# A change to a kernel

A Trainium2 kernel in raw Bass. Each change is traced through the code before it is run; then its result is given, and at the end why.

## The inputs

From the reference program:

~~~python
D_MODEL = 1024
BATCH = 1
SEQ = 256
DEPTH = 2
CHUNK = 64
Q_BLOCK = 128
ROPE_THETA = 500000.0
NORM_EPS = 1e-6
N_MIXERS = 2
DA_HEADS = 8
DA_HEAD_DIM = D_MODEL // (2 * DA_HEADS)
DA_ROT = DA_HEAD_DIM // 4
MLA_HEADS = 16
MLA_Q_RANK = 384
MLA_KV_RANK = 256
MLA_NOPE = 64
MLA_ROPE = 32
MLA_V = 64
FFN_HIDDEN = 2816
CONV_WIDTH = 3
N_DA_LAYERS = (DEPTH + N_MIXERS - 1) // N_MIXERS
N_MLA_LAYERS = DEPTH // N_MIXERS
N_CONV_LAYERS = (DEPTH + N_MIXERS - 1) // N_MIXERS
N_ATTN_LAYERS = DEPTH // N_MIXERS
N_HEADS = 16
N_KV_HEADS = 4
HEAD_DIM = D_MODEL // N_HEADS
GROUP = N_HEADS // N_KV_HEADS
WINDOW = 128
BLOCK = 128
NEG_INF = -1e30
N_BUCKETS = 32
MAX_DISTANCE = 128
PEER_HEADS = 8
N_KEYS = 128
N_EXPERTS = N_KEYS * N_KEYS
PEER_TOPK = 16
QUERY_DIM = 256
SUB_DIM = QUERY_DIM // 2
PEER_CHUNK = 128
RMS_EPS = 1e-6
_drawn_inputs = setup_inputs
def setup_inputs(seed=0):
    out = dict(first_inputs(seed))
    for name, value in second_inputs(seed + 1).items():
        if name != "x":
            out[name + "_2"] = value
    return out
def setup_inputs(seed=0):
    import zlib
    import numpy as np
    out = dict(_drawn_inputs(seed))
    spreads = {}
    factors = {'attn_norm_g': 2.85,
     'ffn_norm_g': 4.421,
     'da_subln_g': 4.836,
     'mla_q_norm_g': 8.0,
     'mla_kv_norm_g': 8.0,
     'ffn_conv_b': 4.578,
     'final_norm_g': 4.127,
     'attn_norm_g_2': 8.0,
     'attn_sink_2': 8.0,
     'rel_bias_2': 8.0,
     'ffn_norm_g_2': 8.0,
     'peer_w_q_2': 3.814,
     'peer_subkeys_2': 3.816,
     'peer_u_2': 4.225,
     'peer_v_2': 3.794,
     'final_norm_g_2': 2.879}
    for name, (base, spread) in spreads.items():
        noise = np.random.default_rng([zlib.crc32(name.encode()), seed]).standard_normal(out[name].shape)
        drawn = base * np.exp(spread * noise) if base else spread * noise
        out[name] = __import__('jax').numpy.asarray(drawn.astype(out[name].dtype))
    for name, factor in factors.items():
        out[name] = (out[name] * factor).astype(out[name].dtype)
    return out
~~~

## The kernel

This version passes the check below. Parts that the changes do not touch are left out, as marked.

~~~python
from contextlib import ExitStack
import numpy as np
import concourse.bass as bass
from concourse import mybir
ALU = mybir.AluOpType
ACT = mybir.ActivationFunctionType
AX = mybir.AxisListType
F32 = mybir.dt.float32
F32R = mybir.dt.float32r
U32 = mybir.dt.uint32
P = 128
T = 256
TT = T // P
D = 1024
KD = D // P
EPS = 1e-6
FFN = 2816
FT = FFN // P
DA_H, DA_DH, DA_ROT = 8, 64, 16
LAMBDA_INIT = 0.8 - 0.6 * float(np.exp(-0.3 * 0))
MLA_H, MLA_QR, MLA_KR, MLA_NOPE, MLA_ROPE, MLA_V = 16, 384, 256, 64, 32, 64
MLA_DQK = MLA_NOPE + MLA_ROPE
MLA_IN = MLA_QR + MLA_KR + MLA_ROPE
GQA_H, GQA_KV, GQA_DH = 16, 4, 64
# ... lines 25 to 28 left out
BLK = 1024
RING = 4
def rope_tables(rot):
    inv = (np.float32(500000.0) ** (-np.arange(0, rot, 2, dtype=np.float32) / np.float32(rot))).astype(np.float32)
    ang = np.arange(T, dtype=np.float32)[:, None] * inv[None]
    return np.cos(ang).astype(np.float32), np.sin(ang).astype(np.float32)
def shape_constants():
# ... lines 36 to 40 left out
    parts = [ident, anti, iota, np.zeros((P, P), np.float32), chunk]
# ... lines 42 to 58 left out
C_IDENT, C_ANTI, C_IOTA, C_MASK = 0, P, 2 * P, 3 * P
C_DCOS = 5 * P
C_DSIN = C_DCOS + TT * DA_ROT // 2
C_MCOS = C_DSIN + TT * DA_ROT // 2
C_MSIN = C_MCOS + TT * MLA_ROPE // 2
C_ALL = C_MSIN + TT * MLA_ROPE // 2
# ... lines 65 to 84 left out
def program(nc, I, consts, hot, out):
# ... lines 86 to 126 left out
        B = plan[f"peer{layer}"][0]
        return B + i if i < LEAD else B + 2 * i - 1
    def v_block(layer, i):
        B = plan[f"peer{layer}"][0] + LEAD
# ... lines 131 to 133 left out
    with ExitStack() as ctx:
# ... lines 135 to 157 left out
        con = sb("con", [P, C_ALL])
# ... lines 159 to 166 left out
        small = sb("small", [P, 256])
# ... lines 168 to 170 left out
        PS = ctx.enter_context(nc.psum_tensor("PS", [P, 8, 512], F32))
        dtab = nc.dram_tensor("rel_bias_table", [GQA_H, 512], F32, kind="Internal").ap()
        def view(start, *dims):
            n = 1
            for d in dims:
                n *= d
            a = arena[:, start:start + n]
            if len(dims) == 1:
                return a
            names = "abcd"[:len(dims)]
            return a.rearrange("p (" + " ".join(names) + ") -> p " + " ".join(names),
                               **{k: d for k, d in zip(names[1:], dims[1:])})
# ... lines 183 to 185 left out
        mask = con[:, C_MASK:C_MASK + 2 * P]
# ... lines 187 to 196 left out
        def S(name):
            if name not in sems:
                sems[name] = ctx.enter_context(nc.semaphore(name))
            return sems[name]
# ... lines 201 to 216 left out
        lam_sum = small[:, 0:2]
        lamt = small[:, 240:248]
        neg_lam = small[:, 4:5]
        ss = small[:, 8:16]
        rstd = small[:, 16:24]
# ... lines 222 to 233 stand in the diff
        minus1 = small[:, 6:7]
        class Att:
            pass
        da = Att()
        da.name, da.nsub, da.nheads, da.e = "da", 2 * DA_H, DA_H, 2 * DA_DH
        da.scale = DA_DH ** -0.5
        da.nqt, da.nkt, da.rows = DA_H, DA_H, P
# ... lines 241 to 247 stand in the diff
        da.place = lambda s: (s // 2, s // 2, s % 2)
        da.sq = view(19968, TT, D)
        da.hb, da.otmp = view(22528, 4, 384), view(24064, TT, P)
        da.tmp = view(21504, 2, TT, 32, DA_ROT // 2)
        mla = Att()
        mla.name, mla.nsub, mla.nheads, mla.e = "mla", MLA_H, MLA_H, MLA_V
        mla.scale = MLA_DQK ** -0.5
# ... lines 255 to 267 stand in the diff
        mla.tmp = view(23872, 2, TT, MLA_H, MLA_ROPE // 2)
        mla.kpe = view(23872 + 1024, TT, MLA_ROPE)
        mla.ktmp = view(23872 + 1100, 2, TT, MLA_ROPE // 2)
        gqa = Att()
        gqa.name, gqa.nsub, gqa.nheads, gqa.e = "gqa", GQA_H, GQA_H, GQA_DH
        gqa.scale = GQA_DH ** -0.5
        gqa.nqt, gqa.nkt, gqa.rows = GQA_H // 2, GQA_KV, P
        gqkv = view(0, TT, (GQA_H + 2 * GQA_KV) * GQA_DH)
# ... lines 276 to 289 stand in the diff
        for a in (da, mla):
            a.segs = [(0, 0, P), (1, P, T)]
            a.blocks = [(0, 0, 0), (1, 0, P), (1, 1, T)]
        gqa.segs = [(0, 0, T), (1, T, T)]
        gqa.blocks = [(0, 0, 0), (0, 1, P), (1, 0, T), (1, 1, T + P)]
# ... lines 295 to 302 stand in the diff
        skT = view(14336, 16, P)
        sv = view(16384, TT, 16, TOPK)
# ... lines 305 to 335 left out
        aux_at, aux_bank = {}, {}
# ... lines 337 to 339 left out
        def _(pe):
            aux_free = []
            acc_free = {}
            bank_free = {}
# ... lines 344 to 363 left out
            def rows_group(B, G0, per, ncol, k0=0, ex=0):
                pair = 2 * (G0 % 2)
                kc, last = k0, k0 + sum(per) - 1
# ... lines 367 to 448 left out
            def turn(name, src):
                base, kcs = xt[name]
                for j in range((kcs + 1) // 2):
                    ks = [k for k in (2 * j, 2 * j + 1) if k < kcs]
# ... lines 453 to 469 left out
            def attention(a, groups):
# ... lines 471 to 491 left out
                def scores(s):
                    qt, kt, c2 = a.place(s)
                    b = aux((nm, "s", s), [(am, 2 * s + 2)], bank())
                    pe.wait_ge(aq, qt + 1)
                    pe.wait_ge(ak, len(a.kT) * (kt + 1))
# ... lines 497 to 506 left out
                def values(s):
                    pe.wait_ge(ap, s + 1)
                    h = s // 2 if a is da else s
                    if a is da and s % 2 == 0 and h >= 2:
# ... lines 511 to 526 stand in the diff
                    for t in range(TT):
                        i = pe.matmul(PS[:, b, t * T:(t + 1) * T], anti,
                                      gqkv[:, t, (GQA_H + GQA_KV) * GQA_DH:(GQA_H + 2 * GQA_KV) * GQA_DH], start=True, stop=True)
                    i.then_inc(aux_full, 1)
                for s in range(a.nsub + 5):
# ... lines 532 to 535 left out
                    if 0 <= s - 3 < a.nsub:
                        turn_weights(s - 3)
                    if s == 5:
                        for g in groups:
# ... lines 540 to 550 stand in the diff
                gelu_made, a_made = S("gelu_made"), S("a_made")
                h0 = (P - LEAD) * layer - LEAD
                def hidden(i, ex=0, exa=0):
# ... lines 554 to 729 left out
            rows_linear("mla_uq", [([2, 1], 512, 0)] * 3)
            rows_linear("mla_ukv", [([2], 512, 3)] * 4)
# ... lines 732 to 738 stand in the diff
            wide("mla_wo", xh, xl, KD)
            ffn(1, "n3")
# ... lines 741 to 748 left out
            for layer in range(2):
                if layer:
                    norm("n6")
                    rows_linear("gqa_qkv", [([2] * 4, 512, 0)] * 3)
# ... lines 753 to 759 stand in the diff
                    wide("gqa_wo", xh, xl, KD)
                norm("n7" if layer else "n5")
# ... lines 762 to 764 left out
        def _(act):
            cp = nc.scalar
            def split(B, size=BLK, ex=0):
                s = B % RING
                act.wait_ge(raw_in[s], landed[B] + 4 * ex)
                if B >= RING:
                    act.wait_ge(split_used, B - RING + 1 + ex)
                cp.activation(hi[:, s, 0:size], raw[:, s, 0:size], ACT.Copy).then_inc(hi_made, 1)
# ... lines 773 to 787 left out
            def norm(name, gain=None):
# ... lines 789 to 791 left out
                def scale(t):
                    act.wait_ge(S("rstd_made"), 2 * i + t + 1)
                    cp.activation(XS[:, t, 512:D], X[:, t, 512:D], ACT.Copy, scale=rstd[:, t:t + 1]).then_inc(xs_made, 1)
                def root(t):
                    act.wait_ge(ms_made, 2 * i + t + 1)
                    cp.activation(ss[:, 6 + t:7 + t], ss[:, 4 + t:5 + t], ACT.Sqrt).then_inc(rt_made, 1)
# ... lines 798 to 816 left out
            def rows_copy(name, g, G0, size, dst, bank_ex=0, ex=0):
                cp.copy(dst(0), PS[:, 2 * (G0 % 2), 0:size]).then_inc(S("copied_act"), 1)
            def attention(a):
                nm = a.name
                w_all = P * len(a.blocks)
                def soft(s):
# ... lines 823 to 829 left out
                    for t, c, w in a.segs:
                        cp.activation(a.S[:, s, c:c + w], a.S[:, s, c:c + w], ACT.Tanh, scale=-1.0,
                                      bias=nmax[:, s, t:t + 1]).then_inc(S(f"{nm}_tanh_made"), 1)
                def probs(s):
                    act.wait_ge(aux_full, aux_at[(nm, "p", s)])
                    if s >= a.ring:
                        act.wait_ge(S(f"{nm}_values_made"), s - a.ring + 1)
                    cp.activation(a.PT[:, s % a.ring, 0:w_all], PS[:, aux_bank[(nm, "p", s)], 0:w_all], ACT.Square,
# ... lines 838 to 844 stand in the diff
                        if j < a.nkt:
                            act.wait_ge(S(f"{nm}_kT_made"), len(a.kT) * (j + 1))
                        cp.activation(a.qT[0:a.rows, j, :], PS[0:a.rows, aux_bank[(nm, "qk", j)], 0:T], ACT.Copy,
# ... lines 848 to 852 left out
                    if a is da and s % 2 == 0 and 0 <= s - 8 < a.nsub:
                        h = (s - 8) // 2
                        act.wait_ge(S("da_o_read"), 2 * h + 2)
                        for t in range(TT):
                            cp.activation(da.sq[:, t, h * a.e:(h + 1) * a.e], da.O[:, t, h * a.e:(h + 1) * a.e], ACT.Square,
                                          accum_out=sst[:, t * DA_H + h:t * DA_H + h + 1]).then_inc(S("da_sq_made"), 1)
                    if a is gqa and s == a.nsub:
                        act.wait_ge(S("sink_diff"), 1)
                        cp.activation(sink_e, sink_e, ACT.Tanh).then_inc(S("sink_tanh"), 1)
                    if a is gqa and s == a.nsub + 1:
                        act.wait_ge(S("sink_recip"), 1)
                        cp.activation(sink_e, sink_e, ACT.Square, scale=2.0, bias=minus1).then_inc(S("sink_exp"), 1)
                splits_to(plan[f"{nm}_wo"][0] + AHEAD)
                if a is da:
                    act.wait_ge(S("da_ms_made"), 1)
                    cp.activation(rst_root, sst, ACT.Sqrt).then_inc(S("da_rt_made"), 1)
# ... lines 869 to 874 left out
            act.dma_start(dtab, dsb[0:GQA_H, :]).then_inc(S("table_out"), 16)
            B, G0 = plan["da_qkv"]
# ... lines 877 to 883 stand in the diff
                    for b in range(4):
                        split(B + 4 * (g + 1) + b, BLK, it * 8)
                    qkv_copy(g, it)
# ... lines 887 to 895 left out
            def ffn(layer, nm, gain):
# ... lines 897 to 900 left out
                def conv_a(g, it=0):
                    act.wait_ge(split_used, B + 4 * g + 4 + it * 8)
                    for n in range(4):
                        col = (2 * g + n if n < 2 else FT + 2 * g + n - 2) + it * 4
                        cp.activation(cbuf[:, g % 2, n, :], PS[:, 2 * ((G0 + g) % 2) + n // 2, (n % 2) * T:(n % 2 + 1) * T],
                                      ACT.Identity, scale=pT[:, bass.ds(W + 4 * FT + col, 1)],
                                      bias=pT[:, bass.ds(W + 6 * FT + col, 1)]).then_inc(S("conv_a"), 1)
# ... lines 908 to 935 left out
            def rows_linear(name, groups, dst):
# ... lines 937 to 943 left out
                def copy(g):
                    act.wait_ge(split_used, ends[g])
                    o = dst(0, g)
                    ps = PS[:, 2 * ((G0 + g) % 2), 0:groups[g][1]]
                    cp.copy(o, ps if len(o.shape) == 2 else ps.rearrange("p (a b) -> p a b", b=o.shape[2])).then_inc(S("copied_act"), 1)
# ... lines 949 to 955 left out
            act.wait_ge(S("copied_dve"), tcopies["mla_in"] + 2)
            act.wait_ge(S("copied_act"), tcopies["mla_in"] + 2)
# ... lines 958 to 963 left out
            cp.activation(sst[:, 4:8], sst[:, 0:4], ACT.Sqrt).then_inc(S("mla_rt"), 1)
# ... lines 965 to 970 left out
            for g in range(4):
                if g < 3:
# ... lines 973 to 979 stand in the diff
            splits_to(plan["mla_wo"][0] + 8 + 2)
            ffn(1, "n3", G_FFN + KD)
# ... lines 982 to 985 left out
            for g in range(6):
                if g < 5:
                    splits_to(B + 4 * g + 8)
                if g < 2:
                    act.wait_ge(split_used, B + 4 * g + 4)
                    p = 2 * ((G0 + g) % 2)
                    cp.copy(cvC[:, 4 * g:4 * g + 4, :].rearrange("p (a c) b -> p a (c b)", a=2), PS[:, p:p + 2, :]).then_inc(S("mix_read"), 1)
# ... lines 993 to 997 left out
                else:
                    act.wait_ge(S("mix_y"), g - 3)
                    k = 4 * (g - 4)
                    cp.copy(actH[:, k:k + 4, :], cvY[:, g - 4, :, :]).then_inc(S("mix_hi"), 1)
            splits_to(plan["cout"][0] + 8 + 2)
            def routing(layer):
# ... lines 1004 to 1021 left out
                def lead(j):
                    act.wait_ge(split_used, u_block(layer, j) + 1)
                    cp.activation(lead_row(layer, j), PS[:, j % 4, 0:T], ACT.Gelu).then_inc(S("lead_gelu"), 1)
# ... lines 1025 to 1027 left out
                cp.activation(tv, tv, ACT.Tanh, scale=0.25).then_inc(S("weights_tanh"), 1)
# ... lines 1029 to 1031 left out
                cp.activation(tv, tv, ACT.Square, scale=2.0, bias=minus1).then_inc(S("weights_exp"), 1)
# ... lines 1033 to 1035 left out
                def batch(b):
                    act.wait_ge(aux_full, n0 + b + 1)
                    src = PS[:, 4 + (n0 + b) % 4, :].rearrange("p (t i) -> p t i", t=4)
                    dst = G[:, :, 4 * b:4 * b + 4].rearrange("p i t -> p t i")
                    cp.copy(dst, src).then_inc(S("dense_read"), 1)
# ... lines 1041 to 1045 left out
            def peer(layer):
# ... lines 1047 to 1050 left out
                def gelu(i, exa=0):
                    act.wait_ge(split_used, u_block(layer, i) + 1 + 2 * exa)
                    act.wait_ge(S("a_made"), a0 + i - 1 + exa)
                    cp.activation(gl[:, i % 2, :], PS[:, 6 + i % 2, 0:T], ACT.Gelu).then_inc(S("gelu_made"), 1)
                def lead_high(i, ex=0):
# ... lines 1056 to 1059 left out
                    cp.activation(Ah[:, i % 2, :], g, ACT.Copy).then_inc(S("lead_high"), 1)
# ... lines 1061 to 1082 left out
            norm("n5", G_FFN2)
            act.dma_start(skT, I["peer_subkeys_2"][0]).then_inc(S("keys_in"), 16)
            routing(0)
# ... lines 1086 to 1096 stand in the diff
            norm("n7", G_FFN2 + KD)
            act.dma_start(skT, I["peer_subkeys_2"][1]).then_inc(S("keys_in"), 16)
            routing(1)
# ... lines 1100 to 1106 left out
        def _(dve):
# ... lines 1108 to 1110 left out
            def link(ins):
                chain[0] += 1
                ins.then_inc(step, 1)
                dve.wait_ge(step, chain[0])
            def last(instructions):
                for ins in instructions:
                    chain[0] += 1
                    ins.then_inc(step, 1)
                dve.wait_ge(step, chain[0])
            def split(B, size=BLK, ex=0):
                s = B % RING
                dve.wait_ge(hi_made, made(B) + ex)
                V.tensor_tensor(lo[:, s, 0:size], raw[:, s, 0:size], hi[:, s, 0:size].bitcast(F32),
                                ALU.subtract).then_inc(lo_made, 1)
# ... lines 1125 to 1151 left out
            def turned(name, gain):
                base, kcs = xt[name]
                for k in range(kcs):
                    b = 4 + (aux_at[(name, k // 2)] - 1) % 4
                    dve.wait_ge(xt_hi, base + min(k - k % 2 + 2, kcs))
                    src = PS[:, b, (k % 2) * T:(k % 2 + 1) * T]
# ... lines 1158 to 1164 left out
            def mean(name, t):
                i, adds, j = norms[name]
                dve.wait_ge(sq_made, 4 * i + 2 * t + 2)
                V.tensor_scalar(ss[:, 4 + t:5 + t], ss[:, 2 * t:2 * t + 1], ss[:, 2 * t + 1:2 * t + 2], EPS, ALU.add,
                                ALU.add).then_inc(ms_made, 1)
# ... lines 1170 to 1191 left out
            def add_x(name, B_end, then, gain):
                _, G0 = plan[name]
                for q, (t, w) in enumerate(quarters):
# ... lines 1195 to 1201 left out
                    V.tensor_tensor(X[:, t, w], X[:, t, w], PS[:, 2 * ((G0 + q % 2) % 2) + t, :], ALU.add).then_inc(x_new, 1)
# ... lines 1203 to 1213 left out
            def rope(x1, x2, cos, sin, t1, t2, o1=None, o2=None):
                last([V.tensor_tensor(t1, x1, sin, ALU.mult), V.tensor_tensor(t2, x2, sin, ALU.mult)])
                o1, o2 = (x1 if o1 is None else o1), (x2 if o2 is None else o2)
# ... lines 1217 to 1234 stand in the diff
                    dve.wait_ge(S(f"{nm}_tanh_made"), 2 * s + 2)
                    dve.wait_ge(S(f"{nm}_comp_made"), s + 1)
                    e = a.S[:, s, 0:cols]
                    V.scalar_tensor_tensor(e, e, -1.0, a.hb[:, s % 4, 0:cols], ALU.add, ALU.mult).then_inc(S(f"{nm}_newton"), 1)
                def finish(s):
                    dve.wait_ge(S(f"{nm}_newton"), s + 1)
                    e = a.S[:, s, 0:cols]
# ... lines 1242 to 1253 stand in the diff
                        if j < a.nkt:
                            dve.wait_ge(aux_full, aux_at[(nm, "qk", j)])
                            n = a.rows // len(a.kT)
                            for c in range(len(a.kT)):
                                V.tensor_copy(a.kT[c][c * n:(c + 1) * n, j, :],
                                              PS[c * n:(c + 1) * n, aux_bank[(nm, "qk", j)], T:2 * T]).then_inc(S(f"{nm}_kT_made"), 1)
# ... lines 1260 to 1263 left out
                    if 0 <= s - 2 < a.nsub:
                        finish(s - 2)
                    if a is da and s % 2 == 1 and s >= 7:
# ... lines 1267 to 1273 stand in the diff
                splits_to(plan[f"{nm}_wo"][0] + AHEAD)
                oview = a.O.rearrange("p t (h e) -> p t h e", e=a.e)
                if a is da:
                    dve.wait_ge(S("da_sq_made"), 2 * DA_H)
                    V.tensor_scalar(sst, sst, 1.0 / (2 * DA_DH), EPS, ALU.mult, ALU.add).then_inc(S("da_ms_made"), 1)
                    dve.wait_ge(S("da_rt_made"), 1)
                    link(rsqrt(sst, rst_root, rst, small[:, 240:256]))
                    for t in range(TT):
                        r = rst[:, t * DA_H:(t + 1) * DA_H].unsqueeze(2).to_broadcast([P, DA_H, a.e])
# ... lines 1283 to 1299 stand in the diff
            dve.wait_ge(aux_full, aux_at["params"])
            b = 4 + (aux_at["params"] - 1) % 4
            link(V.tensor_copy(pT[:, :], PS[:, b, 0:N_COLS]))
# ... lines 1303 to 1315 stand in the diff
            exp_small(lam_sum, lamt[:, 0:2], lamt[:, 2:4].bitcast(mybir.dt.int32), lamt[:, 4:6], lamt[:, 6:8])
            link(V.memset(minus1, -1.0))
            link(V.tensor_scalar(sinks, sinks, 0.25, None, ALU.mult))
            link(V.tensor_scalar(neg_sinks, sinks, -1.0, None, ALU.mult))
            link(V.tensor_scalar(subg, subg, 1.0 - LAMBDA_INIT, None, ALU.mult))
# ... lines 1321 to 1346 stand in the diff
            def ffn(layer):
                B, G0 = plan[f"up{layer}"]
# ... lines 1349 to 1359 left out
                def prod_out(g, it=0):
# ... lines 1361 to 1363 left out
                    V.scalar_tensor_tensor(sil[:, g % 2, :], sil[:, g % 2, :], 1.0, gate, ALU.add, ALU.mult).then_inc(S("gate_made"), 1)
# ... lines 1365 to 1394 left out
            def rows_linear(name, groups, dst):
# ... lines 1396 to 1403 left out
                for g in range(len(groups)):
# ... lines 1405 to 1407 left out
                    V.tensor_copy(dst(1, g), PS[:, 2 * ((G0 + g) % 2) + 1, 0:groups[g][1]]).then_inc(S("copied_dve"), 1)
# ... lines 1409 to 1411 left out
            for x, r in ((0, MLA_QR), (2, MLA_KR)):
                V.tensor_scalar(sst[:, x:x + 2], sst[:, x:x + 2], 1.0 / r, EPS, ALU.mult, ALU.add).then_inc(S("mla_ms"), 1)
# ... lines 1414 to 1421 left out
            dve.wait_ge(S("copied_act"), tcopies["mla_in"] + 2)
            R = MLA_ROPE // 2
            c0 = MLA_QR + MLA_KR
            for t in range(TT):
                cos = con[:, C_MCOS + t * R:C_MCOS + (t + 1) * R]
                sin = con[:, C_MSIN + t * R:C_MSIN + (t + 1) * R]
                rope(proj[:, t, c0:c0 + R], proj[:, t, c0 + R:c0 + 2 * R], cos, sin, mla.ktmp[:, 0, t], mla.ktmp[:, 1, t],
                     mla.kpe[:, t, 0:R], mla.kpe[:, t, R:2 * R])
            for t in range(TT):
                link(V.tensor_copy(mk[:, t, :, MLA_NOPE:MLA_DQK], mla.kpe[:, t, :].unsqueeze(1).to_broadcast([P, MLA_H, MLA_ROPE])))
            rows_linear("mla_uq", [([2, 1], 512, 0)] * 3,
# ... lines 1433 to 1444 stand in the diff
            for t in range(TT):
                cos = con[:, C_MCOS + t * R:C_MCOS + (t + 1) * R].unsqueeze(1).to_broadcast([P, MLA_H, R])
                sin = con[:, C_MSIN + t * R:C_MSIN + (t + 1) * R].unsqueeze(1).to_broadcast([P, MLA_H, R])
                rope(mq[:, t, :, MLA_NOPE:MLA_NOPE + R], mq[:, t, :, MLA_NOPE + R:MLA_DQK], cos, sin,
                     mla.tmp[:, 0, t], mla.tmp[:, 1, t])
            dve.wait_ge(S("copied_act"), tcopies["mla_ukv"] + 4)
            dve.wait_ge(S("copied_dve"), tcopies["mla_ukv"] + 4)
            dve.wait_ge(S("mla_v0"), 4)
            dve.wait_ge(S("mla_v1"), 4)
            V.tensor_copy(small[:, 5:6], neg_lam).then_inc(S("mla_rows_ready"), 1)
# ... lines 1455 to 1461 left out
            for g in range(6):
# ... lines 1463 to 1467 left out
                if g in (2, 3):
# ... lines 1469 to 1475 left out
                    ks = range(4 * (g - 2), 4 * (g - 1))
# ... lines 1477 to 1489 left out
            def routing(layer):
# ... lines 1491 to 1531 left out
                V.tensor_tensor(cand2[:, :, :, 0:TOPK], tv, tv[:, :, :, 0:1].to_broadcast([P, TT, PH, TOPK]), ALU.subtract).then_inc(step, 1)
# ... lines 1533 to 1548 left out
                for c in range(2):
# ... lines 1550 to 1556 left out
                    V.tensor_reduce(sel[:, c].rearrange("p t k -> p (t k)"), seltmp[c].rearrange("p g k m -> p (g k) m"),
                                    AX.X, ALU.add).then_inc(S("sel_made"), 1)
# ... lines 1559 to 1561 left out
                V.reciprocal(tv, tv).then_inc(S("weights_recip"), 1)
# ... lines 1563 to 1566 left out
                V.tensor_tensor(sel[:, 2].rearrange("p t (h k) -> p t h k", h=PH), tv,
                                wsum.unsqueeze(3).to_broadcast([P, TT, PH, TOPK]), ALU.mult).then_inc(S("sel_made"), 1)
# ... lines 1569 to 1578 left out
                def batch(b, ex=0):
# ... lines 1580 to 1584 left out
                    for k in range(4):
                        t = 4 * b + k + 4 * ex
                        V.tensor_scalar(oh[:, b % HOTS, 0, k * P:(k + 1) * P], iota, selT[:, 0, bass.ds(t, 1)],
                                        selT[:, 2, bass.ds(t, 1)], ALU.is_equal, ALU.mult).then_inc(hot, 1)
# ... lines 1589 to 1632 left out
            dve.wait_ge(S("copied_act"), tcopies["gqa_qkv"] + 3)
            dve.wait_ge(S("copied_dve"), tcopies["gqa_qkv"] + 3)
            last([V.tensor_copy(kdup[:, t], gqkv[:, t, D:D + GQA_KV * GQA_DH].rearrange("p (g d) -> p g d", d=GQA_DH)
                                .unsqueeze(2).to_broadcast([P, GQA_KV, 2, GQA_DH])) for t in range(TT)])
            V.tensor_copy(small[:, 5:6], neg_lam).then_inc(S("gqa_rows_ready"), 1)
# ... lines 1638 to 1643 left out
        def _(pool):
            def attention(a):
                cols = a.segs[-1][1] + a.segs[-1][2]
                def double(s):
                    pool.wait_ge(S(f"{a.name}_max_made"), 2 * s + 2)
                    nc.gpsimd.tensor_scalar(twice[:, s, :], nmax[:, s, :], 2.0, None, ALU.mult).then_inc(S(f"{a.name}_twice_made"), 1)
                def plus_one(s):
                    pool.wait_ge(S(f"{a.name}_guess_made"), 2 * s + 2)
                    h = a.hb[:, s % 4, 0:cols]
                    nc.gpsimd.tensor_scalar(h, h, 1.0, None, ALU.add).then_inc(S(f"{a.name}_comp_made"), 1)
# ... lines 1654 to 1660 left out
            for layer in range(2):
# ... lines 1662 to 1665 left out
                for n in range(4):
                    w = slice(2 * n, 2 * n + 2)
                    nc.gpsimd.tensor_tensor(xw[:, w, :], xl[:, w, :].bitcast(F32), xh[:, w, :].bitcast(F32),
                                            ALU.add).then_inc(S("x_whole"), 1)
# ... lines 1670 to 1705 left out
        def _(sp):
# ... lines 1707 to 1753 left out
            def ffn(layer):
# ... lines 1755 to 1757 left out
                def group(it):
                    for b in range(4):
# ... lines 1760 to 1763 left out
                        src = w[:, k:k + 4, bass.ds(FFN * (b % 2) + it * T, T)]
# ... lines 1765 to 1837 left out
    arrays, I = {}, {}
# ... lines 1839 to 1846 left out
        I[name] = nc.dram_tensor("in_" + name, a.shape, mybir.dt.from_np(a.dtype), kind="ExternalInput").ap()
# ... lines 1848 to 1855 left out
~~~

## The check

Each version is built for the chip and then run in the instruction-level simulator with its race detector on. The run must end, and the outputs must be finite and agree with the reference within bounds. A version can fail by a data race, a semaphore race, a deadlock, NaN or inf, wrong values, a read of memory that it has not written, or a refusal by the build. The simulator fills memory that was never written with NaN and refuses most reads of bytes that still belong to an earlier tile.

## Change 1, to the kernel above

~~~diff
--- before.py
+++ after.py
@@ -222,12 +222,11 @@
         sinks = small[:, 24:40]
         neg_sinks = small[:, 40:56]
         subg = small[:, 56:57]
-        ones = small[:, 57:58]
         nmax = small[:, 64:96].rearrange("p (s t) -> p s t", t=TT)
         twice = small[:, 96:128].rearrange("p (s t) -> p s t", t=TT)
-        den = small[:, 96:128].rearrange("p (s t) -> p s t", t=TT)
+        den = small[:, 96:128]
         rden = small[:, 128:160].rearrange("p (s t) -> p s t", t=TT)
-        sink_e = small[:, 160:192].rearrange("p (s t) -> p s t", t=TT)
+        sink_e = small[:, 160:192]
         sst = small[:, 192:208]
         rst = small[:, 208:224]
         rst_root = small[:, 64:80]
@@ -241,7 +240,8 @@
         qkv = view(0, TT, 3 * D)
         da.qsrc = lambda t, j: qkv[:, t, j * P:(j + 1) * P]
         da.ksrc = lambda t, j: qkv[:, t, D + j * P:D + (j + 1) * P]
-        da.v = lambda t, h: qkv[:, t, 2 * D + h * P:2 * D + (h + 1) * P]
+        vda = view(24576, TT, DA_H, 2 * DA_DH + 1)
+        da.v = lambda t, h: vda[:, t, h, :]
         da.qT, da.kT = view(6144, DA_H, T), [view(8192, DA_H, T), view(10240, DA_H, T)]
         da.S, da.PT = view(12288, 16, 384), view(18432, 4, 384)
         da.O = qkv[:, :, 0:D]
@@ -255,13 +255,13 @@
         mla.nqt, mla.nkt, mla.rows = MLA_H, MLA_H, MLA_DQK
         proj = view(0, TT, MLA_IN)
         mq = view(1344, TT, MLA_H, MLA_DQK)
-        mv = view(4416, TT, MLA_H, MLA_V)
+        mv = view(26944, TT, MLA_H, MLA_V + 1)
         mk = view(6464, TT, MLA_H, MLA_DQK)
         mla.qsrc = lambda t, j: mq[:, t, j, :]
         mla.ksrc = lambda t, j: mk[:, t, j, :]
         mla.v = lambda t, h: mv[:, t, h, :]
         mla.qT, mla.kT = view(9536, MLA_H, T), [view(13632, MLA_H, T)]
-        mla.S, mla.PT = view(17728, 16, 384), view(23872, MLA_H, 384)
+        mla.S, mla.PT = view(17728, 16, 384), view(23872, 8, 384)
         mla.O = view(1344, TT, D)
         mla.hb = view(30016, 4, 384)
         mla.place = lambda s: (s, s, 0)
@@ -276,14 +276,14 @@
         kdup = view(3072, TT, GQA_KV, 2, GQA_DH)
         gqa.qsrc = lambda t, j: gqkv[:, t, j * P:(j + 1) * P]
         gqa.ksrc = lambda t, j: kdup[:, t, j, :, :].rearrange("p c d -> p (c d)")
-        vback = view(27648, TT, GQA_KV * GQA_DH)
-        gqa.v = lambda t, h: vback[:, t, (h // 4) * GQA_DH:(h // 4 + 1) * GQA_DH]
+        vback = view(27648, TT, GQA_KV, GQA_DH + 1)
+        gqa.v = lambda t, h: vback[:, t, h // 4, :]
         gqa.hb = view(25600, 4, 512)
-        gqa.qT, gqa.kT = view(4096, 8, T), [view(6144, 4, T), view(28160, 4, T)]
+        gqa.qT, gqa.kT = view(4096, 8, T), [view(6144, 4, T), view(28176, 4, T)]
         gqa.S, gqa.PT = view(7168, 16, 512), view(23552, 4, 512)
         gqa.O = gqkv[:, :, 0:D]
         gqa.place = lambda s: (s // 2, s // 4, s % 2)
-        gbias = view(15360, TT, GQA_H, T)
+        gbias = view(15360, 3, GQA_H, P)
         for a in (da, mla, gqa):
             a.ring = a.PT.shape[1]
             a.need = (lambda s: s) if a is mla else (lambda s: s // 2)
@@ -295,8 +295,12 @@
         def new_pairs(a, s):
             last = a.need(min(s + 2, a.nsub - 1))
             return range(0 if s == 0 else a.need(min(s + 1, a.nsub - 1)) + 1, last + 1)
-        def den_bank(a, h):
-            return 3 + h % 2 if a is da else 4
+        def sums_at(t, s):
+            q = t * 16 + s
+            return q // 7, (q % 7) * 65
+        def sums_in(b):
+            n = min(7, 2 * 16 - 7 * b)
+            return 7 * b, n, PS[:, b, 0:n * 65].rearrange("p (q e) -> p q e", e=65)
         rq = view(0, 16, T)
         rsc = view(4096, TT, 16, P)
         rsc2 = view(8192, TT, 16, P)
@@ -511,16 +515,10 @@
                         pe.wait_ge(S("da_o_read"), 2 * (h - 1))
                     for t in range(TT):
                         ks = [(n, kt) for n, (qt, kt, _) in enumerate(a.blocks) if qt == t]
-                        if a is da:
-                            c = (2 * t + s % 2) * a.e
-                            o = PS[:, h % 3, c:c + a.e]
-                        else:
-                            c = h * a.e
-                            o = PS[:, 2 * t + c // 512, c % 512:c % 512 + a.e]
+                        b, c = (2 * (h % 2) + t, (s % 2) * (a.e + 1)) if a is da else sums_at(t, s)
                         for n, kt in ks:
-                            w = a.PT[:, s % a.ring, n * P:(n + 1) * P]
-                            pe.matmul(o, w, a.v(kt, h), start=(kt == 0), stop=(n == ks[-1][0]))
-                            i = pe.matmul(PS[:, den_bank(a, h), 2 * s + t:2 * s + t + 1], w, ones, start=(kt == 0), stop=(n == ks[-1][0]))
+                            i = pe.matmul(PS[:, b, c:c + a.e + 1], a.PT[:, s % a.ring, n * P:(n + 1) * P], a.v(kt, h),
+                                          start=(kt == 0), stop=(n == ks[-1][0]))
                     i.then_inc(av, 1)
                 if a is gqa:
                     b = aux((nm, "v"), [(S("v_turned"), 1)], bank())
@@ -540,11 +538,14 @@
                             acc_ready(g)
                         if a is gqa:
                             pe.wait_ge(S("v_turned"), 1)
+                        if a is da:
+                            pe.wait_ge(S("copied_act"), 6)
+                            pe.wait_ge(S("copied_dve"), 6)
                     if s >= 5:
                         values(s - 5)
                 ao = S(f"{nm}_o_read")
-                acc_free[groups[-1]] = acc_free[groups[-1] - 1] = [(ao, 2 * DA_H if a is da else 2)]
-                bank_free[4] = [(ao, 2 * DA_H if a is da else 2)]
+                acc_free[groups[-1]] = acc_free[groups[-1] - 1] = [(ao, 2 * DA_H if a is da else 5)]
+                bank_free[4] = [(ao, 2 * DA_H if a is da else 5)]
             def peer(layer):
                 B, G0 = plan[f"peer{layer}"]
                 a0 = layer * P
@@ -732,7 +733,7 @@
             G0 = plan["mla_wo"][1]
             acc_free[G0 - 1] = acc_free[G0 - 3]
             attention(mla, (G0, G0 + 1))
-            acc_free[G0 - 2] = acc_free[G0 - 1] = [(S("mla_o_read"), 2)]
+            acc_free[G0 - 2] = acc_free[G0 - 1] = [(S("mla_o_read"), 5)]
             pe.wait_ge(S("mla_o_made2"), 2)
             turn("omla", lambda t, k: mla.O[:, t, k * P:(k + 1) * P])
             fresh[0] = xt["omla"][0]
@@ -753,7 +754,7 @@
                     G0 = plan["gqa_wo"][1]
                     acc_free[G0 - 1] = acc_free[G0 - 3]
                     attention(gqa, (G0, G0 + 1))
-                    acc_free[G0 - 2] = acc_free[G0 - 1] = [(S("gqa_o_read"), 2)]
+                    acc_free[G0 - 2] = acc_free[G0 - 1] = [(S("gqa_o_read"), 5)]
                     pe.wait_ge(S("gqa_o_made2"), 2)
                     turn("ogqa", lambda t, k: gqa.O[:, t, k * P:(k + 1) * P])
                     fresh[0] = xt["ogqa"][0]
@@ -838,7 +839,8 @@
                                   scale=0.5, bias=minus1).then_inc(S(f"{nm}_pT_made"), 1)
                 if a is gqa:
                     act.wait_ge(aux_full, aux_at[(nm, "v")])
-                    cp.copy(vback.rearrange("p t d -> p (t d)"), PS[:, aux_bank[(nm, "v")], :]).then_inc(S("v_turned"), 1)
+                    cp.copy(vback[:, :, :, 0:GQA_DH],
+                            PS[:, aux_bank[(nm, "v")], :].rearrange("p (t g d) -> p t g d", t=TT, d=GQA_DH)).then_inc(S("v_turned"), 1)
                 for s in range(a.nsub + (8 if a is da else 4)):
                     for j in new_pairs(a, s) if s < a.nsub else ():
                         act.wait_ge(aux_full, aux_at[(nm, "qk", j)])
@@ -877,7 +879,12 @@
             def qkv_copy(g, it=0):
                 ex = it * 2
                 act.wait_ge(split_used, B + 4 * g + 4 + ex * 4)
-                cp.copy(qkv[:, 0, bass.ds(g * 512 + ex * 512, 512)], PS[:, 2 * ((G0 + g) % 2), :]).then_inc(S("copied_act"), 1)
+                src = PS[:, 2 * ((G0 + g) % 2), :]
+                if g >= 4:
+                    cp.copy(vda[:, 0, 4 * g - 16:4 * g - 12, 0:2 * DA_DH],
+                            src.rearrange("p (h e) -> p h e", e=2 * DA_DH)).then_inc(S("copied_act"), 1)
+                else:
+                    cp.copy(qkv[:, 0, bass.ds(g * 512 + ex * 512, 512)], src).then_inc(S("copied_act"), 1)
             splits_to(4)
             with act.Fori(0, 2, 1) as it:
                 for g in (0, 1):
@@ -973,7 +980,7 @@
                     splits_to(B + g + 2)
                 act.wait_ge(split_used, B + g + 1)
                 both = PS[:, 2 * ((G0 + g) % 2), :].rearrange("p (h c d) -> p h c d", h=4, c=2)
-                cp.copy(mv[:, 0, 4 * g:4 * g + 4, :], both[:, :, 1, :]).then_inc(S("mla_v0"), 1)
+                cp.copy(mv[:, 0, 4 * g:4 * g + 4, 0:MLA_V], both[:, :, 1, :]).then_inc(S("mla_v0"), 1)
                 cp.copy(mk[:, 0, 4 * g:4 * g + 4, 0:MLA_NOPE], both[:, :, 0, :]).then_inc(S("copied_act"), 1)
             attention(mla)
             turned("omla", None)
@@ -1086,11 +1093,14 @@
             peer(0)
             norm("n6", G_ATTN2)
             act.wait_ge(S("table_out"), 16)
-            for t in range(TT):
-                for k in range(TT):
-                    src = bass.AP(dtab.tensor, P + P * t - P * k, [[1, P], [512, GQA_H], [1, P]])
-                    act.dma_start(gbias[:, t, :, k * P:(k + 1) * P], src).then_inc(S("bias_in"), 16)
+            def bias_heads(n):
+                for x in range(3):
+                    src = bass.AP(dtab.tensor, 4 * n * 512 + P * (2 - x), [[1, P], [512, 4], [1, P]])
+                    act.dma_start(gbias[:, x, 4 * n:4 * n + 4, :], src).then_inc(S(f"bias_in{n}"), 16)
+            bias_heads(0)
             rows_linear("gqa_qkv", [([2] * 4, 512, 0)] * 3, lambda t, g: gqkv[:, t, g * 512:(g + 1) * 512])
+            for n in range(1, 4):
+                bias_heads(n)
             attention(gqa)
             turned("ogqa", None)
             splits_to(plan["gqa_wo"][0] + 8 + 2)
@@ -1217,18 +1227,22 @@
                 last([V.tensor_tensor(o1, x1, cos, ALU.mult), V.tensor_tensor(o2, x2, cos, ALU.mult)])
                 last([V.tensor_tensor(o1, o1, t2, ALU.subtract), V.tensor_tensor(o2, o2, t1, ALU.add)])
             def clear_keys(a):
-                last([V.memset(a.kT[0][P // 2:P, :, :], 0.0), V.memset(a.kT[1][0:P // 2, :, :], 0.0)])
+                v = vda if a is da else vback
+                last([V.memset(a.kT[0][P // 2:P, :, :], 0.0), V.memset(a.kT[1][0:P // 2, :, :], 0.0),
+                      V.memset(v[:, :, :, a.e:a.e + 1], 1.0)])
             def attention(a):
                 nm = a.name
                 cols = a.segs[-1][1] + a.segs[-1][2]
-                if a is gqa:
-                    dve.wait_ge(S("bias_in"), 64)
                 def largest(s):
                     dve.wait_ge(aux_full, aux_at[(nm, "s", s)])
                     b = aux_bank[(nm, "s", s)]
+                    if a is gqa and s % 4 == 0:
+                        dve.wait_ge(S(f"bias_in{s // 4}"), 48)
                     for t, c, w in a.segs:
-                        extra = gbias[:, t, s, :] if a is gqa else mask[:, 2 * P - w:2 * P]
-                        V.tensor_tensor_reduce(a.S[:, s, c:c + w], PS[:, b, c:c + w], extra, -1.0,
+                        extra = gbias[:, 1 - t:3 - t, s, :] if a is gqa else mask[:, 2 * P - w:2 * P].unsqueeze(1)
+                        k = w // P if a is gqa else 1
+                        V.tensor_tensor_reduce(a.S[:, s, c:c + w].rearrange("p (k n) -> p k n", k=k),
+                                               PS[:, b, c:c + w].rearrange("p (k n) -> p k n", k=k), extra, -1.0,
                                                neg_sinks[:, s:s + 1] if a is gqa else 3.0e38, ALU.add, ALU.min,
                                                nmax[:, s, t:t + 1]).then_inc(S(f"{nm}_max_made"), 1)
                 def begin(s):
@@ -1242,12 +1256,13 @@
                     V.scalar_tensor_tensor(e, e, 4.0, a.hb[:, s % 4, 0:cols], ALU.add, ALU.mult).then_inc(S(f"{nm}_w_made"), 1)
                 def head_out(h):
                     dve.wait_ge(S("da_values_made"), 2 * h + 2)
-                    o = PS[:, h % 3, :].rearrange("p (t c e) -> p t c e", t=TT, c=2)
-                    link(V.reciprocal(rden[:, 2 * h:2 * h + 2, :], PS[:, den_bank(da, h), 4 * h:4 * h + 4].rearrange("p (s t) -> p s t", t=TT)))
+                    b = 2 * (h % 2)
+                    o = PS[:, b:b + 2, 0:2 * (a.e + 1)].rearrange("p t (c e) -> p t c e", c=2)
+                    link(V.reciprocal(rden[:, 2 * h:2 * h + 2, :].rearrange("p c t -> p t c"), o[:, :, :, a.e]))
                     link(V.tensor_scalar(rden[:, 2 * h + 1, :], rden[:, 2 * h + 1, :], neg_lam, None, ALU.mult))
-                    last([V.tensor_scalar(da.otmp[:, t, :], o[:, t, 0, :], rden[:, 2 * h, t:t + 1], None, ALU.mult) for t in range(TT)])
+                    last([V.tensor_scalar(da.otmp[:, t, :], o[:, t, 0, 0:a.e], rden[:, 2 * h, t:t + 1], None, ALU.mult) for t in range(TT)])
                     for t in range(TT):
-                        V.scalar_tensor_tensor(da.O[:, t, h * a.e:(h + 1) * a.e], o[:, t, 1, :], rden[:, 2 * h + 1, t:t + 1],
+                        V.scalar_tensor_tensor(da.O[:, t, h * a.e:(h + 1) * a.e], o[:, t, 1, 0:a.e], rden[:, 2 * h + 1, t:t + 1],
                                                da.otmp[:, t, :], ALU.mult, ALU.add).then_inc(S("da_o_read"), 1)
                 for s in range(a.nsub + (6 if a is da else 2)):
                     for j in new_pairs(a, s) if s < a.nsub else ():
@@ -1267,7 +1282,8 @@
                         head_out((s - 7) // 2)
                 if a is gqa:
                     dve.wait_ge(S("gqa_max_made"), 2 * GQA_H)
-                    V.tensor_tensor(sink_e, nmax, sinks.unsqueeze(2).to_broadcast([P, GQA_H, TT]), ALU.add).then_inc(S("sink_diff"), 1)
+                    V.tensor_tensor(sink_e.rearrange("p (t s) -> p s t", t=TT), nmax, sinks.unsqueeze(2).to_broadcast([P, GQA_H, TT]),
+                                    ALU.add).then_inc(S("sink_diff"), 1)
                     dve.wait_ge(S("sink_tanh"), 1)
                     link(V.tensor_scalar(sink_e, sink_e, -1.0, 1.0, ALU.mult, ALU.add))
                     V.reciprocal(sink_e, sink_e).then_inc(S("sink_recip"), 1)
@@ -1283,17 +1299,21 @@
                         V.tensor_tensor(oview[:, t], oview[:, t], r, ALU.mult).then_inc(S("da_o_made2"), 1)
                     return
                 dve.wait_ge(S(f"{nm}_values_made"), a.nsub)
-                sums = PS[:, 4, 0:2 * a.nsub].rearrange("p (s t) -> p s t", t=TT)
+                parts = [sums_in(b) for b in range(5)]
+                inv = rden.rearrange("p s t -> p (s t)")
                 if a is gqa:
                     dve.wait_ge(S("sink_exp"), 1)
-                    link(V.tensor_tensor(den, sums, sink_e, ALU.add))
-                    sums = den
-                link(V.reciprocal(rden, sums))
-                for t in range(TT):
-                    pv = PS[:, 2 * t:2 * t + 2, :].rearrange("p a (h e) -> p (a h) e", e=a.e)
-                    r = rden[:, :, t:t + 1].to_broadcast([P, a.nheads, a.e])
-                    V.tensor_tensor(oview[:, t], pv, r, ALU.mult).then_inc(S(f"{nm}_o_read"), 1)
-                dve.wait_ge(S(f"{nm}_o_read"), 2)
+                    last([V.tensor_tensor(den[:, q:q + n], o[:, :, a.e], sink_e[:, q:q + n], ALU.add) for q, n, o in parts])
+                    link(V.reciprocal(inv, den))
+                else:
+                    last([V.reciprocal(inv[:, q:q + n], o[:, :, a.e]) for q, n, o in parts])
+                for q, n, o in parts:
+                    cuts = [q] + [x for x in (16,) if q < x < q + n] + [q + n]
+                    for x0, x1 in zip(cuts, cuts[1:]):
+                        i = V.tensor_tensor(oview[:, x0 // 16, x0 % 16:x0 % 16 + x1 - x0, :], o[:, x0 - q:x1 - q, 0:a.e],
+                                            inv[:, x0:x1].unsqueeze(2).to_broadcast([P, x1 - x0, a.e]), ALU.mult)
+                    i.then_inc(S(f"{nm}_o_read"), 1)
+                dve.wait_ge(S(f"{nm}_o_read"), 5)
                 V.tensor_copy(rstd[:, 4:5], rstd[:, 0:1]).then_inc(S(f"{nm}_o_made2"), 2)
             norm("n0")
             dve.wait_ge(params_in, 16 * N_PARAMS)
@@ -1303,13 +1323,17 @@
             dve.wait_ge(aux_full, aux_at["rel"])
             V.tensor_scalar(dsb[0:GQA_H, :], PS[0:GQA_H, 4 + (aux_at["rel"] - 1) % 4, :], 0.25, None,
                             ALU.mult).then_inc(S("rel_table"), 1)
-            link(V.memset(ones, 1.0))
             V.memset(minus1, -1.0).then_inc(S("params_turned"), 1)
             turned("n0", G_ATTN)
             B, G0 = plan["da_qkv"]
             def qkv_copy(g, it=0):
                 dve.wait_ge(split_used, B + 4 * g + 4 + it * 8)
-                V.tensor_copy(qkv[:, 1, bass.ds(g * 512 + it * 1024, 512)], PS[:, 2 * ((G0 + g) % 2) + 1, :]).then_inc(S("copied_dve"), 1)
+                src = PS[:, 2 * ((G0 + g) % 2) + 1, :]
+                if g >= 4:
+                    V.tensor_copy(vda[:, 1, 4 * g - 16:4 * g - 12, 0:2 * DA_DH],
+                                  src.rearrange("p (h e) -> p h e", e=2 * DA_DH)).then_inc(S("copied_dve"), 1)
+                else:
+                    V.tensor_copy(qkv[:, 1, bass.ds(g * 512 + it * 1024, 512)], src).then_inc(S("copied_dve"), 1)
             splits_to(3)
             link(V.tensor_tensor(lamp, lamv[:, 0:2, :], lamv[:, 2:4, :], ALU.mult))
             link(V.tensor_reduce(lam_sum, lamp, AX.X, ALU.add))
@@ -1321,26 +1345,25 @@
             link(V.tensor_tensor(neg_lam, lam_sum[:, 1:2], lam_sum[:, 0:1], ALU.subtract))
             link(V.tensor_scalar(neg_lam, neg_lam, -LAMBDA_INIT, None, ALU.add))
             splits_to(4)
-            with dve.Fori(0, 2, 1) as it:
-                for g in (0, 1):
-                    for b in range(4):
-                        split(B + 4 * (g + 1) + b, BLK, it * 8)
-                    qkv_copy(g, it)
-            for b in range(4):
-                split(B + 20 + b)
+            heads = qkv[:, :, 0:2 * D].rearrange("p t (x g d) -> p t x g d", x=2, d=DA_DH)
+            R = DA_ROT // 2
+            def rope_heads(x, t):
+                dve.wait_ge(S("copied_act"), 2 * x + 2)
+                dve.wait_ge(S("copied_dve"), 2 * x + 2)
+                cos = con[:, C_DCOS + t * R:C_DCOS + (t + 1) * R].unsqueeze(1).to_broadcast([P, 16, R])
+                sin = con[:, C_DSIN + t * R:C_DSIN + (t + 1) * R].unsqueeze(1).to_broadcast([P, 16, R])
+                rope(heads[:, t, x, :, 0:R], heads[:, t, x, :, R:2 * R], cos, sin, da.tmp[:, 0, t, 0:16], da.tmp[:, 1, t, 0:16])
             clear_keys(da)
-            qkv_copy(4)
+            for g in range(5):
+                for b in range(4):
+                    split(B + 4 * (g + 1) + b)
+                    if g in (2, 4) and b % 2:
+                        rope_heads(g // 2 - 1, b // 2)
+                if g == 4:
+                    V.tensor_copy(small[:, 5:6], neg_lam).then_inc(S("da_rows_ready"), 1)
+                qkv_copy(g)
             qkv_copy(5)
             nxt[0] = B + 24
-            dve.wait_ge(S("copied_act"), 6)
-            dve.wait_ge(S("copied_dve"), 6)
-            heads = qkv[:, :, 0:2 * D].rearrange("p t (g d) -> p t g d", d=DA_DH)
-            R = DA_ROT // 2
-            for t in range(TT):
-                cos = con[:, C_DCOS + t * R:C_DCOS + (t + 1) * R].unsqueeze(1).to_broadcast([P, 32, R])
-                sin = con[:, C_DSIN + t * R:C_DSIN + (t + 1) * R].unsqueeze(1).to_broadcast([P, 32, R])
-                rope(heads[:, t, :, 0:R], heads[:, t, :, R:2 * R], cos, sin, da.tmp[:, 0, t], da.tmp[:, 1, t])
-            V.tensor_copy(small[:, 5:6], neg_lam).then_inc(S("da_rows_ready"), 1)
             attention(da)
             turned("oda", subg)
             wide("da_wo", 8, "n1", G_FFN)
@@ -1433,12 +1456,13 @@
                         lambda t, g: arena[:, 1344 + t * 1536 + g * 512:1344 + t * 1536 + (g + 1) * 512])
             B, G0 = plan["mla_ukv"]
             splits_to(B + 1)
+            link(V.memset(mv[:, :, :, MLA_V:MLA_V + 1], 1.0))
             for g in range(4):
                 if g < 3:
                     splits_to(B + g + 2)
                 dve.wait_ge(split_used, B + g + 1)
                 both = PS[:, 2 * ((G0 + g) % 2) + 1, :].rearrange("p (h c d) -> p h c d", h=4, c=2)
-                V.tensor_copy(mv[:, 1, 4 * g:4 * g + 4, :], both[:, :, 1, :]).then_inc(S("mla_v1"), 1)
+                V.tensor_copy(mv[:, 1, 4 * g:4 * g + 4, 0:MLA_V], both[:, :, 1, :]).then_inc(S("mla_v1"), 1)
                 V.tensor_copy(mk[:, 1, 4 * g:4 * g + 4, 0:MLA_NOPE], both[:, :, 0, :]).then_inc(S("copied_dve"), 1)
             dve.wait_ge(S("copied_act"), tcopies["mla_uq"] + 3)
             dve.wait_ge(S("copied_dve"), tcopies["mla_uq"] + 3)
~~~

### Trace

1. The diff, in order.
- `small` views: `ones` goes; `den` and `sink_e` become flat [P,32].
- da: new `vda` at 24576. mla: `mv` moves to 26944 with rows of 65, and PT goes from 16 slots to 8. gqa: `vback` gets rows of 65, `kT[1]` moves to 28176, `gbias` becomes [3,16,128].
- `den_bank` is replaced by `sums_at`/`sums_in`.
- PE `values`: one matmul of e+1 columns. New waits on `copied_act`/`copied_dve` 6 at s == 5. `o_read` targets go from 2 to 5.
- ACT: `vback`, `vda` and `mv` copies; bias DMAs on four semaphores.
- DVE: `clear_keys` also writes ones; `largest`, `head_out`, the sink and the final division change; the qkv loop is unrolled with rope inside; `mv` ones are set.

2. Arena space.
- da: PT ends 18432+1536=19968, sq 22016, tmp 21504..22528, hb 24064, otmp 24320. `vda` takes 2·8·129=2064, so 24576..26640: clear of all these.
- mla: PT 23872+3072=26944; `mv` 2·16·65=2080, to 29024; hb starts at 30016. `tmp`, `kpe` and `ktmp` (to 25036) lie under PT, not under `mv`.
- gqa: hb ends 27648; `vback` 520, to 28168; `kT[1]` 28176..29200. `gbias` 6144, 15360..21504, inside its old span.
- The places of `dsb` and most of the routing buffers are left out, as is the `clear_keys(gqa)` call, so overlaps with those cannot be judged.

3. PSUM columns. `sums_at`: q=t·16+s. q=0 gives bank 0 col 0; q=16 gives bank 2 col 130; q=31 gives bank 4 col 195, ending at 260. Seven sums take 455 columns, within the bank. da uses bank `2 * (h % 2) + t`, columns 0..129 and 129..258. No matmul crosses a bank.

4. Does `start` in a shared bank spoil a neighbour's sum? The Trainium skill's PSUM page says a first matmul clears written-bits over the whole bank, not data, and harms only another group still open. For one (s,t) the loop runs kt=0 and then kt=1 back to back, closing the group before the next start. Finished sums keep their data.

5. da bank reuse. Head 2 writes banks 0 and 1, last used by head 0. The kept wait `2 * (h - 1)` is 2 there, and head 0 increments `da_o_read` twice, on the reads of c=1. Its c=0 reads and its reciprocal were awaited by `last` and `link`. Head 7 waits 12, which covers heads 0..5; head 5 shares its banks. While head h is read, PE writes the other pair. That holds at the first, middle and last trips.

6. Heads 0 and 1 enter banks 0..3 formerly holding qkv groups. `da_rows_ready` now fires before copies 4 and 5. At s == 5 PE waits `copied_act` and `copied_dve` 6 before `values(0)`, so both the bank reads and the `vda` values are complete. The ones were awaited in `clear_keys` before `da_rows_ready`.

7. Unrolled qkv loop on DVE. At g=2, blocks B+12 and B+13 are split, then `rope_heads(0,0)` waits for 2 copies. ACT issues copy 1 before splitting B+12, and the DVE split of B+12 needs that hi part; group 1's blocks B+4..B+7 were split at g=0. No cycle. At g=4 the wait is for 4 copies; ACT issues copy 3 before its split of B+20. `last` no longer has anything to do with a Fori, so Python's `chain` count stays true. `made(B)` is left out, but direct constant splits such as B+20 were already used.

8. Rope shapes: `heads` is t, x=2, g=16, d=64; x=0 is q (groups 0,1), x=1 is k (groups 2,3). Each slice is [P,16,8], matching cos, sin and `da.tmp[..., 0:16]`. The x=1 pass reuses tmp after the x=0 pass ended in `last`.

9. mla ring of 8. `probs(8)` waits `values_made` 1, and `probs(15)` waits 8. PE runs values five places behind, less than eight, so the producer is not waiting for a value that depends on itself. The da and gqa rings of 4 use the same lines.

10. `mv` ones are set under `link` before the DVE copies; ACT writes only columns 0:64. PE's `mla_rows_ready` comes after the ones and after `mla_v0`, `mla_v1` at 4. The mix of writers touches disjoint bytes.

11. Bias. Old (t,k) offset is P+P·t−P·k. New x=0,1,2 gives 2P, P, 0. For t=0, slice 1:3 gives P, 0; for t=1, slice 0:2 gives 2P, P. Both match. Each `bias_in{n}` receives exactly three DMAs, 48, and the wait is for all of it, so a partial count cannot satisfy it. Waits fall at s=0,4,8,12; DVE order carries heads between. ACT issues all groups before its attention. The operands are [P,2,128] on all sides; the mask has a size-1 dim. One PSUM input each.

12. gqa v. The copy is [P,2,4,64] from 512 columns; `v_turned` guards the values, and `clear_keys` the ones. `gqa.v` gives 65 columns for head h//4.

13. Final division. `sink_e` is written through "p (t s) -> p s t", so index q agrees with `sums_in`. Parts start at 0,7,14,21,28 with sizes 7,7,7,7,4. mla takes reciprocals of column 64 directly; gqa adds the sink first. `last` awaits all five. Both kinds read one PSUM tensor at a time.

14. Part 14..20 is cut at 16: heads 14,15 of t=0, then 0..4 of t=1. Only the second instruction increments `o_read`. Is the first covered when PE reads `O` or rewrites bank 2? The PSUM page calls the VectorE queue strict FIFO, but that alone is issue order. The VectorE page adds that the next op normally starts after the pipe drains, with unheld ops able to start earlier, and that one intervening op removed the measured stale read. Here several instructions and the wait for `o_read` 5 precede the `tensor_copy` that raises `o_made2`. A real overlap is very unlikely; whether the race detector credits it is the remaining doubt, since every other printed VectorE instruction carries its own increment.

15. Counts: `o_read` gives 5 increments, and all four printed PE targets plus the DVE wait say 5. `ones` has no printed reader left. Removing its `link` takes away the wait on that memset.

16. da reciprocal: output "p c t -> p t c" and input `o[:, :, :, a.e]` are both [P,2,2] in the same order; the negation of row 2h+1 is linked.

17. Weighing: no certain fault is met. The riskiest new access is the write and bank-2 read of heads 14,15 without an own increment, closed by the later VectorE instructions in the same queue and the `dve.wait_ge(S(f"{nm}_o_read"), 5)`. If that is not credited, a data race would come first. The forecast is a pass.

Verdict before the run: it passes the check (chance of passing: 70 in 100).

### Result

The version passed the check. It also gave the right result on a Trainium2 chip.

## Why change 1 passed

A near version failed with a semaphore race:

~~~text
SemaphoreRace: DVE (I-13179) waits for semaphore $200 bias_in >= 48, which can be met by Activation (I-9805) (incremented it to 16), Activation (I-9806) (incremented it to 32), Activation (I-9807) (incremented it to 48) and also by Activation (I-9850) (incremented it to 160), Activation (I-9851) (incremented it to 176), Activation (I-9852) (incremented it to 192): on hardware the wait may pass after either.
~~~

From that version to this one:

~~~diff
--- before.py
+++ after.py
@@ -1097,5 +1097,5 @@
                 for x in range(3):
                     src = bass.AP(dtab.tensor, 4 * n * 512 + P * (2 - x), [[1, P], [512, 4], [1, P]])
-                    act.dma_start(gbias[:, x, 4 * n:4 * n + 4, :], src).then_inc(S("bias_in"), 16)
+                    act.dma_start(gbias[:, x, 4 * n:4 * n + 4, :], src).then_inc(S(f"bias_in{n}"), 16)
             bias_heads(0)
             rows_linear("gqa_qkv", [([2] * 4, 512, 0)] * 3, lambda t, g: gqkv[:, t, g * 512:(g + 1) * 512])
@@ -1238,5 +1238,5 @@
                     b = aux_bank[(nm, "s", s)]
                     if a is gqa and s % 4 == 0:
-                        dve.wait_ge(S("bias_in"), 48 * (s // 4 + 1))
+                        dve.wait_ge(S(f"bias_in{s // 4}"), 48)
                     for t, c, w in a.segs:
                         extra = gbias[:, 1 - t:3 - t, s, :] if a is gqa else mask[:, 2 * P - w:2 * P].unsqueeze(1)
~~~

The likeliest break was the bias load, now waited for in four parts instead of once. Each call `bias_heads(n)` issues three DMAs; heads 0 to 3 are waited for at s = 0, while later groups may still be in flight.

What keeps it right is `.then_inc(S(f"bias_in{n}"), 16)` with `dve.wait_ge(S(f"bias_in{s // 4}"), 48)`. Each semaphore receives 3 · 16 = 48 in all, so the wait needs every increment of its own group and no other group can supply one.

The near version put all four groups on `S("bias_in")`, 192 in all, and waited for `48 * (s // 4 + 1)`. Its message says the wait for 48 can be met by I-9805 to I-9807 and also by I-9850 to I-9852, which brought it to 160, 176 and 192. Those second three are likely the last group, n = 3.

The deciding rule is in the message and in the Trainium skill's DMA page: DMAs finish independently, so transfers in flight on one semaphore can fill another's count. The kernel before the change also used one semaphore, but waited for 64, the whole of its four DMAs.

The passing version also gave the right result on the chip; no chip run of the near version is given.

The trace in hindsight. Step 11 decided it: three DMAs per `bias_in{n}`, 48, and a wait "for all of it". That recounts correctly and is exactly what the near version lacked, though step 17 ranked another place as riskiest.

Step 7 is false in "`last` no longer has anything to do with a Fori": the removed loop held only `split` and `qkv_copy`, and rope stood outside it, so `last` was not in that loop before either.

Step 14's doubt, the first instruction of part 14 to 20 without its own increment, is settled for the simulator by its pass; the chip run gave no wrong result.

Step 2 left the `dsb` and routing overlaps open and step 7 rested on an unseen `made(B)`; the simulator's pass shows no fault there.

Step 4 is too wide in "For one (s,t) the loop runs kt=0 and then kt=1": by `a.blocks`, t = 0 of da and mla has kt=0 alone, which opens and closes its group in one matmul, so the step's conclusion stands.

To carry over. When one wait for a set of DMAs is split into waits for successive groups, check that each group has its own semaphore and that each wait equals that semaphore's full total, or that on a shared one each later group's increments are ordered after the wait or after the increments it counts; otherwise a cumulative count on a shared one can be met by a later group's transfers.
